# Prologue rework: pre-norm gain applied by token through a PE-broadcast gain row, token-wise transposes and splits, first two weight splits moved to GpSimd

A Trainium2 kernel in raw Bass, reviewed for correctness before it was run.

## The reference

~~~python
import math
import jax, jax.numpy as jnp
from jax import lax
import numpy as np
D_MODEL = 1024
BATCH = 1
SEQ = 512
DEPTH = 1
DEC_BATCH = 8
DEC_SEQ = 8
PAST_LEN = 4096
PAGE_SIZE = 128
GLA_HEADS = 4
GLA_DK = (D_MODEL // 2) // GLA_HEADS
GLA_DV = D_MODEL // GLA_HEADS
GLA_GATE_RANK = 16
GLA_TAU = 16.0
HGRN_EXPAND = 128
HGRN_HEADS = D_MODEL // HGRN_EXPAND
HGRN_DV = D_MODEL // HGRN_HEADS
LB_FLOOR = 1e-20
D_FF = ((8 * D_MODEL // 3 + 255) // 256) * 256
CHUNK = 64
EPS = 1e-6
SPLIT_SIZES = (
    GLA_HEADS * GLA_DK,
    GLA_HEADS * GLA_DK,
    GLA_HEADS * GLA_DV,
    GLA_HEADS * GLA_DV,
    GLA_GATE_RANK,
    HGRN_HEADS * HGRN_EXPAND,
    HGRN_HEADS * HGRN_EXPAND,
    HGRN_HEADS * HGRN_DV,
    HGRN_HEADS * HGRN_DV,
    D_MODEL,
    D_MODEL,
)
D_IN = sum(SPLIT_SIZES)
kernel_name = "gla_hgrn2_parallel_decoder_step"
def rms_norm(x, w):
    xf = x.astype(jnp.float32)
    y = xf * lax.rsqrt(jnp.mean(xf * xf, axis=-1, keepdims=True) + EPS)
    return (y * w.astype(jnp.float32)).astype(x.dtype)
def chunked_gated_linear(q, k, v, log_a, s0):
    B, L, H, dk = q.shape
    dv = v.shape[-1]
    c = math.gcd(L, CHUNK)
    n = L // c
    def to_chunks(t):
        return t.astype(jnp.float32).reshape(B, n, c, H, t.shape[-1]).transpose(1, 0, 3, 2, 4)
    causal = jnp.tril(jnp.ones((c, c), dtype=bool))[None, None, :, :, None]
    def step(S, inp):
        qc, kc, vc, gc = inp
        b = jnp.cumsum(gc, axis=2)
        o_inter = jnp.einsum('bhtk,bhkv->bhtv', qc * jnp.exp(b), S)
        diff = b[:, :, :, None, :] - b[:, :, None, :, :]
        decay = jnp.where(causal, jnp.exp(jnp.where(causal, diff, 0.0)), 0.0)
        scores = jnp.einsum('bhtk,bhsk,bhtsk->bhts', qc, kc, decay)
        o = o_inter + jnp.einsum('bhts,bhsv->bhtv', scores, vc)
        b_last = b[:, :, -1:, :]
        S_new = jnp.exp(b_last[:, :, 0, :])[..., None] * S + jnp.einsum(
            'bhsk,bhsv->bhkv', kc * jnp.exp(b_last - b), vc)
        return S_new, o
    S_fin, o = lax.scan(step, s0.astype(jnp.float32),
                        (to_chunks(q), to_chunks(k), to_chunks(v), to_chunks(log_a)))
    o = o.transpose(1, 0, 3, 2, 4).reshape(B, L, H, dv)
    return o, S_fin
def head_norm_gate(o, w, gate):
    y = o * lax.rsqrt(jnp.mean(o * o, axis=-1, keepdims=True) + EPS) * w.astype(jnp.float32)
    B, L, H, d = o.shape
    g = jax.nn.silu(gate.astype(jnp.float32)).reshape(B, L, H, d)
    return (y * g).reshape(B, L, H * d)
def token_mix(h, w_in_l, w_lr2_l, b_lr_l, gla_onorm_l, log_lb_l, log1m_lb_l,
              hgrn_onorm_l, w_out_l, s_gla, s_hg):
    B, L, _ = h.shape
    split_points = [int(p) for p in np.cumsum(SPLIT_SIZES)[:-1]]
    proj = h @ w_in_l
    (gq, gk, gv, gg, glr, hq, hf, hi, hg, ga, gb) = jnp.split(proj, split_points, axis=-1)
    q = gq.reshape(B, L, GLA_HEADS, GLA_DK) * (GLA_DK ** -0.5)
    k = gk.reshape(B, L, GLA_HEADS, GLA_DK)
    v = gv.reshape(B, L, GLA_HEADS, GLA_DV)
    log_a = jax.nn.log_sigmoid((glr @ w_lr2_l + b_lr_l).astype(jnp.float32)) / GLA_TAU
    log_a = log_a.reshape(B, L, GLA_HEADS, GLA_DK)
    o_gla, s_gla_new = chunked_gated_linear(q, k, v, log_a, s_gla)
    o_gla = head_norm_gate(o_gla, gla_onorm_l, gg)
    z = hf.astype(jnp.float32)
    log_f = jnp.logaddexp(log_lb_l, log1m_lb_l + jax.nn.log_sigmoid(z))
    key = jnp.exp(log1m_lb_l + jax.nn.log_sigmoid(-z))
    q2 = hq.reshape(B, L, HGRN_HEADS, HGRN_EXPAND)
    k2 = key.reshape(B, L, HGRN_HEADS, HGRN_EXPAND)
    lf = log_f.reshape(B, L, HGRN_HEADS, HGRN_EXPAND)
    v2 = hi.reshape(B, L, HGRN_HEADS, HGRN_DV)
    o_hg, s_hg_new = chunked_gated_linear(q2, k2, v2, lf, s_hg)
    o_hg = head_norm_gate(o_hg, hgrn_onorm_l, hg)
    merged = (jax.nn.sigmoid(ga.astype(jnp.float32)) * o_gla
              + jax.nn.sigmoid(gb.astype(jnp.float32)) * o_hg).astype(h.dtype)
    return merged @ w_out_l, s_gla_new, s_hg_new
def swiglu(h, w_ffn_in_l, w_ffn_out_l):
    a, u = jnp.split(h @ w_ffn_in_l, 2, axis=-1)
    return (jax.nn.silu(a) * u) @ w_ffn_out_l
def setup_inputs(seed: int = 0) -> dict:
    key = jax.random.key(seed)
    ks = jax.random.split(key, 16)
    f32 = jnp.float32
    nrm = lambda k, s, sc: jax.random.normal(k, s, f32) * sc
    gain = lambda k, s: 1.0 + 0.05 * jax.random.normal(k, s, f32)
    return {
        "x_prompt": nrm(ks[0], (BATCH, SEQ, D_MODEL), 1.0),
        "x_sample": nrm(ks[1], (DEC_BATCH, DEC_SEQ, D_MODEL), 1.0),
        "state_gla": nrm(ks[2], (DEPTH, DEC_BATCH, GLA_HEADS, GLA_DK, GLA_DV), 0.5),
        "state_hgrn": nrm(ks[3], (DEPTH, DEC_BATCH, HGRN_HEADS, HGRN_EXPAND, HGRN_DV), 0.5),
        "norm_mix_pre": gain(ks[4], (DEPTH, D_MODEL)),
        "norm_mix_post": gain(ks[5], (DEPTH, D_MODEL)),
        "norm_ffn_pre": gain(ks[6], (DEPTH, D_MODEL)),
        "norm_ffn_post": gain(ks[7], (DEPTH, D_MODEL)),
        "w_in": nrm(ks[8], (DEPTH, D_MODEL, D_IN), D_MODEL ** -0.5),
        "gla_w_lr2": nrm(ks[9], (DEPTH, GLA_GATE_RANK, GLA_HEADS * GLA_DK), GLA_GATE_RANK ** -0.5),
        "gla_b_lr": nrm(ks[10], (DEPTH, GLA_HEADS * GLA_DK), 0.1),
        "gla_onorm": gain(ks[11], (DEPTH, GLA_DV)),
        "hgrn_lb": nrm(ks[12], (DEPTH, HGRN_HEADS * HGRN_EXPAND), 0.5),
        "hgrn_onorm": gain(ks[13], (DEPTH, HGRN_DV)),
        "w_out": nrm(ks[14], (DEPTH, D_MODEL, D_MODEL), D_MODEL ** -0.5),
        "w_ffn_in": nrm(jax.random.fold_in(ks[15], 0), (DEPTH, D_MODEL, 2 * D_FF), D_MODEL ** -0.5),
        "w_ffn_out": nrm(jax.random.fold_in(ks[15], 1), (DEPTH, D_FF, D_MODEL), D_FF ** -0.5),
    }
def reference(x_prompt, x_sample, state_gla, state_hgrn, norm_mix_pre, norm_mix_post,
              norm_ffn_pre, norm_ffn_post, w_in, gla_w_lr2, gla_b_lr, gla_onorm,
              hgrn_lb, hgrn_onorm, w_out, w_ffn_in, w_ffn_out):
    sm = jax.nn.softmax(hgrn_lb.astype(jnp.float32), axis=0)
    lb = jnp.cumsum(sm, axis=0) - sm[0:1]
    lb = jnp.clip(lb, 0.0, 1.0 - 1e-6)
    log_lb = jnp.log(jnp.maximum(lb, LB_FLOOR))
    log1m_lb = jnp.log1p(-lb)
    B = x_prompt.shape[0]
    zero_gla = jnp.zeros((B, GLA_HEADS, GLA_DK, GLA_DV), jnp.float32)
    zero_hg = jnp.zeros((B, HGRN_HEADS, HGRN_EXPAND, HGRN_DV), jnp.float32)
    xp, xs = x_prompt, x_sample
    gla_p, gla_s, hg_p, hg_s = [], [], [], []
    for l in range(DEPTH):
        def layer(x, s_gla, s_hg):
            m, s_gla_new, s_hg_new = token_mix(
                rms_norm(x, norm_mix_pre[l]), w_in[l], gla_w_lr2[l], gla_b_lr[l],
                gla_onorm[l], log_lb[l], log1m_lb[l], hgrn_onorm[l], w_out[l], s_gla, s_hg)
            h = x + rms_norm(m, norm_mix_post[l])
            f = swiglu(rms_norm(h, norm_ffn_pre[l]), w_ffn_in[l], w_ffn_out[l])
            return h + rms_norm(f, norm_ffn_post[l]), s_gla_new, s_hg_new
        xp, sgp, shp = layer(xp, zero_gla, zero_hg)
        xs, sgs, shs = layer(xs, state_gla[l], state_hgrn[l])
        gla_p.append(sgp); gla_s.append(sgs); hg_p.append(shp); hg_s.append(shs)
    return (xp, xs, jnp.stack(gla_p), jnp.stack(gla_s), jnp.stack(hg_p), jnp.stack(hg_s))
_drawn_inputs = setup_inputs
def setup_inputs(seed=0):
    import zlib
    import numpy as np
    out = dict(_drawn_inputs(seed))
    spreads = {}
    factors = {}
    for name, (base, spread) in spreads.items():
        noise = np.random.default_rng([zlib.crc32(name.encode()), seed]).standard_normal(out[name].shape)
        drawn = base * np.exp(spread * noise) if base else spread * noise
        out[name] = __import__('jax').numpy.asarray(drawn.astype(out[name].dtype))
    for name, factor in factors.items():
        out[name] = (out[name] * factor).astype(out[name].dtype)
    return out
~~~

## The kernel before

This version passed the check below.

Parts that the change does not touch are left out, as marked.

~~~python
from contextlib import ExitStack
import concourse.bass as bass
import concourse.mybir as mybir
ALU = mybir.AluOpType
ACT = mybir.ActivationFunctionType
F32 = mybir.dt.float32
F32R = mybir.dt.float32r
I32 = mybir.dt.int32
P = 128
D = 1024
KT = D // P
TP, NB, SL = 512, 8, 8
TS = NB * SL
T = TP + TS
HT = T // 2
C = 128
NC = TP // C
NT = NC + 1
GH, HH = 4, 8
GR, DVG = 16, 256
FF = 2816
FT = FF // P
EPS = 1e-6
TAU = 16.0
LEVELS = (1, 2, 4, 8, 16, 32, 64)
NL = len(LEVELS)
G = GH
ENDS = [0]
for _w in (512, 512, 1024, 1024, GR, 1024, 1024, 1024, 1024, 1024, 1024):
    ENDS.append(ENDS[-1] + _w)
GQ, GK, GV, GG, GLR, HQ, HF, HI, HG, GA, GB = ENDS[:-1]
UNITS = [(HF, 256, 0), (HF, 256, 1), (GK, 128, 0), (GQ, 128, 0), (HQ, 256, 0), (HQ, 256, 1),
# ... lines 33 to 35 left out
NU = len(UNITS)
GATE0 = 10
UB = 1 + G * NU
UC = UB + D // P
HALF = D // 2
KPAIRS = FT // 2
ND = 2 * KPAIRS
ORDER = (NC, 0, 1, 2, 3)
OUT_BANK = ((0, 1, 2, 3, 4), (5, 6, 7, 0, 1))
TURN_BANK = (2, 4, 6, 2, 4)
SET = ((6, 7, 2, 3), (0, 1, 4, 5))
F_BANK = {(0, 4): 6, (0, 0): 7, (0, 1): 2, (0, 2): 3, (0, 3): 0, (1, 4): 1, (1, 0): 4, (1, 1): 5, (1, 2): 6, (1, 3): 7}
PRODUCTS = {"m1": ("a11", "b11"), "m2": ("a12", "b21"), "m3": ("s4", "b22"), "m4": ("a22", "t4"),
            "m5": ("s1", "t1"), "m6": ("s2", "t2"), "m7": ("s3", "t3")}
TURN = ("m1", "m6", "m7", "m5", "m2", "m4", "m3")
PAIR_ORDER = ([(0, "m1"), (1, "m1"), (0, "m2"), (1, "m2")] + [(i, m) for i in (0, 1) for m in TURN if m not in ("m1", "m2")]
              + [(i, m) for i in range(2, FT) for m in TURN])
PRODUCT_NO = {im: r for r, im in enumerate(PAIR_ORDER)}
BANK = {"m1": 0, "m2": 0, "m5": 1, "m3": 1, "m6": 2, "m7": 3, "m4": 3}
STARTS = ("m1", "m5", "m6", "m7")
FIRST = {(0, "g2"): 1, (0, "g0"): 2, (0, "g3"): 3, (1, "g0"): 4, (0, "g1"): 5}
FIRST_GROUPS = len(FIRST)
GROUPS = ("g0", "g3", "g2", "g1")
GROUP_OF = {"b11": ("g0", 0), "b21": ("g0", 1), "t2": ("g3", 0), "t4": ("g3", 1), "b22": ("g1", 0), "t1": ("g2", 0), "t3": ("g2", 1)}
LAST_USE = {"g0": "m2", "g3": "m4", "g1": "m3", "g2": "m5"}
X_ORDER = ("a11", "a12", "s2", "s3", "s1", "a22", "s4")
X_PLACE = {"a11": 0, "a12": 1, "a22": 2, "s1": 3, "s2": 4, "s3": 5, "s4": 6}
# ... lines 63 to 72 left out
GSLOT, GOWNER, SPARE = group_slots()
D_SLOTS = (SPARE, GSLOT[FT - 1, "g2"], GSLOT[FT - 1, "g0"], GSLOT[FT - 1, "g3"])
NRAW, NSPL = 2, 3
AFTER = {1: ["decay"], 6: ["diag0", "diag1", "diag2"], 7: ["level0", "v0"], 8: ["level1", "v1"], 9: ["level2", "v2"],
         10: ["level3", "v3"], 11: ["level4"], 12: ["level5"], 13: ["level6"], 14: ["kt0", "kt1"], 15: ["ds0", "ds1"],
         16: ["o0", "o1", "ss0", "o2"], 17: ["ss1", "o3", "ss2", "norm0", "norm1", "norm2", "ss3"]}
STEPS = [s for n in range(NU) for s in AFTER.get(n, [])]
NR = len(STEPS)
STEP = {name: r for r, name in enumerate(STEPS)}
assert NR % 2 == 0
def build(nc, x_prompt, x_sample, state_gla, state_hgrn, norm_mix_pre, norm_mix_post, norm_ffn_pre,
# ... lines 84 to 86 left out
    def sb(name, shape, dt=F32, on=None):
        return (on or keep).enter_context(nc.sbuf_tensor(name, shape, dt))
    def sem(name):
        return keep.enter_context(nc.semaphore(name))
# ... lines 91 to 101 left out
    ps = keep.enter_context(nc.psum_tensor("ps", [P, 8, 512], F32))
    def proj(u):
        return ps[:, 2 * (u % 2):2 * (u % 2) + 2, 0:HT]
    def slot(r):
        return ps[:, 4 + 2 * (r % 2):6 + 2 * (r % 2), :].rearrange("p a b -> p (a b)")
    def halves(ap):
        return ap.rearrange("p (a b) -> p a b", a=2)
    w_raw = [sem(f"w_raw{i}") for i in range(NRAW)]
    w_hi = sem("w_hi")
    w_lo = sem("w_lo")
    unit_done = sem("unit_done")
    unit_free = sem("unit_free")
    step_done = sem("step_done")
    step_free = [sem("step_free0"), sem("step_free1")]
    small = sem("small")
    consts = sem("consts")
    setup = sem("setup")
    x_in = [sem(f"x_in{c}") for c in range(NT)]
    squared = sem("squared")
    scaled = sem("scaled")
    turned = sem("turned")
    x_hi_s = sem("x_hi_s")
    x_lo_s = sem("x_lo_s")
    lb_a = sem("lb_a")
    lb_d = sem("lb_d")
    st_in = sem("st_in")
    st_out = sem("st_out")
    lbj_s = sem("lbj_s")
    z_abs = sem("z_abs")
    l_dve = sem("l_dve")
    l2_act = sem("l2_act")
    qk_in = sem("qk_in")
    lvl = sem("lvl")
    qs = sem("qs")
# ... lines 136 to 161 left out
    def load_unit(eng, u, src, nk=KT):
        eng.dma_start(w_raw_t[:, u % NRAW, 0:nk, :], src).then_inc(w_raw[u % NRAW], 16)
    def rows(t):
        return t.rearrange("p k n -> p (k n)").rearrange("p (a n) -> p a n", a=2)
    def load_out(eng, u):
        half, kp = divmod(u - UB, KT // 2)
        eng.dma_start(rows(w_raw_t[:, u % NRAW, :, :]),
                      wout_v[:, 2 * kp:2 * kp + 2, half * HALF:(half + 1) * HALF]).then_inc(w_raw[u % NRAW], 16)
    def loaded(u, more=0):
        return more * 16 + 16 * (u // NRAW + 1)
    def split_hi(u, nk=KT):
        nc.scalar.activation(w_hi_t[:, u % NSPL, 0:nk, :], w_raw_t[:, u % NRAW, 0:nk, :],
                             ACT.Copy).then_inc(w_hi, 1)
    def split_lo(u, nk=KT):
        nc.vector.tensor_tensor(w_lo_t[:, u % NSPL, 0:nk, :], w_raw_t[:, u % NRAW, 0:nk, :],
                                w_hi_t[:, u % NSPL, 0:nk, :].bitcast(F32), ALU.subtract).then_inc(w_lo, 1)
    def unit_passes(u, out, hi, lo, nk=KT, first=True, last=True, ready=None):
        todo = [(w, x, k) for k in range(nk) for w, x in ((w_lo_t, hi), (w_hi_t, lo), (w_hi_t, hi))]
        for i, (w, x, k) in enumerate(todo):
# ... lines 181 to 190 left out
    A = lambda name, shape, dt=F32: sb(name, shape, dt, sa)
    Z = A("Z", [P, 3, T])
    L4 = A("L4", [P, 4, T])
    T3 = A("T3", [P, 3, T])
    B = A("B", [P, 3, T])
    Q = A("Q", [P, 3, T])
    K = A("K", [P, 3, T])
# ... lines 198 to 215 left out
    pool_w = A("pool_w", [1, 2])
    onm = A("onm", [P, 3])
    lb = A("lb", [P, 6, HH])
    lbj = A("lbj", [P, 2, 2])
    dec = A("dec", [P, 3, NC + NB])
    k_flat = k_t[:, :, :].rearrange("p a b -> p (a b)")
    kblk = [t[:, :, :].rearrange("p a b -> p (a b)")[0:TS, 0:NB * P].rearrange("p (b d) -> p b d", b=NB)
            for t in (T3, B, T3)]
    over, at = {1: Z[:, :, :]}, 0
    for L in (2, 4, 8, 16, 32, 64, 128):
        blocks = (T if L <= SL else TP) // L
        over[L] = B[:, :, :].rearrange("p a b -> p (a b)")[:, at:at + 3 * blocks].rearrange("p (h n) -> p h n", h=3)
        at += 3 * blocks
    assert at <= 3 * T
    xt = [h_t[:, c, :] for c in range(NT)]
    square = v_t[:, :, :].rearrange("p a b -> p (a b)")[:, 0:D]
    sqo = [Z[:, 0, :], Z[:, 1, :], Z[:, 2, :], T3[:, 2, :]]
    head_of = (0, 0, 1, 2)
    def second(ap, L):
        return ap.rearrange("p (n b) -> p n b", b=2 * L)[:, :, L:2 * L]
    block = nc.Block()
    with block:
        @block.sync
        def _(sp):
            for c in range(NT):
                sp.dma_start(xt[c][0:tok(c), :], xp_v[c] if c < NC else xs_v).then_inc(x_in[c], 16)
            load_unit(sp, 0, win_v[:, :, GLR:GLR + P])
            for t, v in ((gain[:, 0, :], norm_mix_pre), (gain[:, 1, :], hgrn_lb),
                         (onm[:, 0:2], gla_onorm), (onm[:, 2:3], hgrn_onorm), (blr4[:, :], gla_b_lr), (wlr4[:, :], gla_w_lr2.rearrange("o r d -> (o r) d"))):
                sp.dma_start(t, v).then_inc(small, 16)
            with nc.sync.Fori(0, G) as j:
                j18 = sp.snap(j * NU)
                for n, (col, width, t) in enumerate(UNITS):
                    first = (j * (width // P) + (col // P + t)) * P + col % P
                    sp.wait_ge(w_lo, j18 + (n + 1))
                    load_unit(sp, n + 1, win_v[:, :, bass.ds(first, P)])
            for u in range(UB, UB + 2):
                sp.wait_ge(w_lo, u)
                load_out(sp, u)
            sp.wait_ge(w_lo, UB + 2)
        @block.gpsimd
        def _(pool):
            n = 0
            def hold(s, value):
                pool.wait_ge(s, value)
                nc.gpsimd.tensor_tensor(pool_w[:, 1:2], pool_w[:, 0:1], pool_w[:, 0:1], ALU.add)
                pool.drain()
            for t in (ident, ones, mask, rowm, pool_w):
                ins = nc.gpsimd.memset(t[:], 0.0 if t is ident else 1.0)
                ins.then_inc(consts, 1)
                n += 1
            pool.wait_ge(consts, n)
            nc.gpsimd.affine_select(out=ident[:], in_=ident[:], compare_op=ALU.not_equal, fill=1.0, base=0,
                                    pattern=[[-1, P]], channel_multiplier=1).then_inc(consts, 1)
            n += 1
            for i, L in enumerate(LEVELS):
                m = mask[:, i, :].rearrange("p (a r) -> p a r", r=L)
                nc.gpsimd.affine_select(out=m, in_=m, compare_op=ALU.is_ge, fill=0.0, base=0,
                                        pattern=[[-2 * L, C // 2 // L], [0, L]], channel_multiplier=1).then_inc(consts, 1)
                n += 1
                pool.wait_ge(consts, n)
                nc.gpsimd.affine_select(out=m, in_=m, compare_op=ALU.is_ge, fill=0.0, base=L - 1,
                                        pattern=[[2 * L, C // 2 // L], [0, L]], channel_multiplier=-1).then_inc(consts, 1)
                n += 1
            nc.gpsimd.affine_select(out=rowm[:], in_=rowm[:], compare_op=ALU.is_ge, fill=0.0, base=0,
                                    pattern=[[-SL, NB]], channel_multiplier=1).then_inc(consts, 1)
            n += 1
            pool.wait_ge(consts, n)
            nc.gpsimd.affine_select(out=rowm[:], in_=rowm[:], compare_op=ALU.is_ge, fill=0.0, base=SL - 1,
                                    pattern=[[SL, NB]], channel_multiplier=-1).then_inc(consts, 1)
            n += 1
            assert n == CONSTS, n
            pool.wait_ge(turned, KT)
            def load_states(j):
                pool.dma_start(ssg[:, :, :], head(gla_v(state_gla), j)).then_inc(st_in, 16)
                for i in range(2):
                    pool.dma_start(ssh[:, :, i, :], head(hgrn_v(state_hgrn), 2 * j + i)).then_inc(st_in, 16)
            def store_states(j, heads=2):
                hold(sp_s, j * 2 + 2)
                pool.dma_start(gla_prompt.rearrange("o b h k v -> k (o b h) v")[:, bass.ds(j, 1), :],
                               sp_t[:, NC - 1:NC, 0:DVG]).then_inc(st_out, 16)
                pool.dma_start(hgrn_prompt.rearrange("o b h k v -> k (o b h) v")[:, bass.ds(2 * j, 2), :],
                               sp_t[:, NC - 1, DVG:2 * DVG].rearrange("k (h v) -> k h v", h=2)).then_inc(st_out, 16)
                hold(ss_s, j * 4 + 2)
                pool.dma_start(head(gla_v(gla_sample), j), ssg[:, :, :]).then_inc(st_out, 16)
                for i in range(heads):
                    hold(ss_s, j * 4 + (3 + i))
                    pool.dma_start(head(hgrn_v(hgrn_sample), 2 * j + i), ssh[:, :, i, :]).then_inc(st_out, 16)
            load_states(0)
            with nc.gpsimd.Fori(0, G - 1) as j:
                store_states(j)
                hold(st_out, j * 80 + 80)
                load_states(j + 1)
            store_states(G - 1, 1)
        @block.scalar
        def _(act):
            scratch = act.alloc_register("act_scratch")
            act.reg_mov(scratch, 0)
            act.preload_act_table_set("natural_log_exp_and_others")
            act.wait_ge(setup, SETUP)
            for c in range(NT):
                act.wait_ge(x_in[c], 16)
                act.activation(square[0:tok(c), :], xt[c][0:tok(c), :], ACT.Square, accum_out=stat[0:tok(c), 0, c:c + 1])
                act.drain()
            act.activation(stat[:, 1, :], stat[:, 0, :], ACT.Ln, scale=1.0 / D, bias=eps_c[:, :])
            act.drain()
            act.activation(stat[:, 1, :], stat[:, 1, :], ACT.Exp, scale=-0.5).then_inc(squared, 1)
            for u in range(2):
                act.wait_ge(w_raw[u % NRAW], loaded(u))
                split_hi(u)
            for k in range(KT):
                if k == 0:
                    act.wait_ge(small, 16 * 6)
                act.wait_ge(turned, k + 1)
                act.activation(x_hi[:, k, :], turn_slot(ps, k)[:, 0:T], ACT.Copy, scale=gain[:, 0, k:k + 1]).then_inc(x_hi_s, 1)
            act.wait_ge(w_raw[2 % NRAW], loaded(2))
            split_hi(2)
            act.wait_ge(lb_d, 1)
            act.activation(lb[:, 1, :], lb[:, 1, :], ACT.Exp).then_inc(lb_a, 1)
            act.wait_ge(lb_d, 2)
            act.activation(lb[:, 5, :], lb[:, 5, :], ACT.Ln, scale=-1.0, bias=one_c[:, :]).then_inc(lb_a, 1)
            act.wait_ge(unit_done, 1)
            act.activation(halves(glr[:, :]), proj(0)[0:GR], ACT.Copy).then_inc(unit_free, 1)
            with nc.scalar.Fori(0, G) as j:
                j18 = act.snap(j * NU)
                jr = act.snap(j * NR)
                hold = lambda s, v: held(act, scratch, s, v)
                def step(name):
                    hold(step_done, jr + (STEP[name] + 1))
                def freed(ins, name):
                    ins.then_inc(step_free[STEP[name] % 2], 1)
                def evacuate(n):
                    hold(unit_done, j18 + (n + 2))
                    src = proj(n + 1)
                    if n < 2:
                        if n == 0:
                            hold(merged_s, j + 1)
                        act.activation(halves(Z[:, 1 + n, :]), src, ACT.Copy).then_inc(unit_free, 1)
                    elif n == 2:
                        act.activation(halves(K[:, 0, :]), src, ACT.Copy).then_inc(unit_free, 1)
                    elif n < 6:
                        act.activation(halves(Q[:, n - 3, :]), src, ACT.Copy,
                                       scale=float(P) ** -0.5 if n == 3 else 1.0).then_inc(unit_free, 1)
                    elif n < GATE0:
                        act.activation(halves(Gt[:, n - 6, :]), src, ACT.Copy).then_inc(unit_free, 1)
                    elif n % 2 == 0:
                        hold(gate_s, j * 4 + ((n - GATE0) // 2 + 1))
                        act.activation(halves(E2[:, 0, :]), src, ACT.Sigmoid).then_inc(unit_free, 1)
                    else:
                        act.activation(halves(E2[:, 1, :]), src, ACT.Sigmoid)
                        act.activation(halves(Gt[:, (n - GATE0) // 2, :]), src, ACT.Copy).then_inc(unit_free, 1)
                def spread(h):
                    for b in range(NB):
# ... lines 369 to 382 left out
                for n in range(NU):
# ... lines 384 to 390 left out
                    if n == 2:
# ... lines 392 to 399 left out
                        act.drain()
                        act.activation(T3[:, :, :], T3[:, :, :], ACT.Ln, bias=one_c[:, :]).then_inc(z_abs, 1)
                    if n == 4:
                        hold(l_dve, j + 1)
# ... lines 404 to 436 left out
                for h in range(3):
# ... lines 438 to 440 left out
                    act.drain()
                    act.activation(Z[:, h, :], Z[:, h, :], ACT.Exp, scale=-0.5).then_inc(rst, 1)
            act.wait_ge(unit_done, UB)
            act.wait_ge(merged_s, G)
            for k in range(KT - 2):
                act.activation(x_hi[:, k, :], merged[:, k, :], ACT.Copy).then_inc(m_hi, 1)
        @block.vector
        def _(dve):
            dve.memset(eps_c[:, :], EPS)
            dve.memset(one_c[:, :], 1.0)
            dve.memset(stat[:, :, :], 1.0).then_inc(setup, 1)
            dve.drain().then_inc(w_lo, 1)
            dve.drain().then_inc(unit_free, 1)
            dve.drain().then_inc(step_free[0], 1)
            dve.drain().then_inc(step_free[1], 1)
            dve.drain().then_inc(gate_s, 1)
            dve.drain().then_inc(merged_s, 1)
            dve.wait_ge(squared, 1)
            for c in range(NT):
                dve.tensor_scalar(xt[c][0:tok(c), :], xt[c][0:tok(c), :], stat[0:tok(c), 1, c:c + 1], None, ALU.mult).then_inc(scaled, 1)
            dve.wait_ge(small, 16 * 6)
            for k in range(KT):
                dve.wait_ge(x_hi_s, k + 1)
                dve.scalar_tensor_tensor(x_lo[:, k, :], turn_slot(ps, k)[:, 0:T], gain[:, 0, k:k + 1],
                                         x_hi[:, k, :].bitcast(F32), ALU.mult, ALU.subtract).then_inc(x_lo_s, 1)
                if k in (KT - 4, KT - 1):
                    u = (KT - 4, KT - 1).index(k)
                    dve.wait_ge(w_hi, u + 1)
                    split_lo(u)
            dve.wait_ge(w_hi, 3)
            split_lo(2)
            dve.tensor_tensor(lb[:, 1, :], gain[:, 1, :], gain[:, 1, :], ALU.subtract).then_inc(lb_d, 1)
            dve.wait_ge(lb_a, 1)
            dve.reciprocal(lb[:, 2, :], lb[:, 1, :])
            dve.drain()
            dve.tensor_tensor(lb[:, 1, :], lb[:, 1, :], lb[:, 2, :], ALU.mult)
            dve.drain()
            dve.tensor_tensor(lb[:, 3, :], lb[:, 1, :], lb[:, 1, :], ALU.subtract)
            dve.drain()
            dve.tensor_scalar(lb[:, 5, :], lb[:, 3, :], 0.0, 1.0 - 1e-6, ALU.max, ALU.min)
            dve.drain()
            dve.tensor_scalar(lb[:, 4, :], lb[:, 5, :], 1e-20, None, ALU.max).then_inc(lb_d, 1)
            dve.wait_ge(lb_a, 2)
            dve.wait_ge(consts, CONSTS)
            with nc.vector.Fori(0, G) as j:
                j18 = dve.snap(j * NU)
# ... lines 487 to 503 left out
                def level_next(i):
                    step(f"level{i}")
                    L = LEVELS[i]
# ... lines 507 to 521 left out
                def level_take(i):
# ... lines 523 to 525 left out
                    L = LEVELS[i]
# ... lines 527 to 551 left out
                def gate(t):
# ... lines 553 to 555 left out
                    dve.scalar_tensor_tensor(Gt[:, t, :], Gt[:, t, :], onm[:, min(t, 2):min(t, 2) + 1], E2[:, 0, :],
                                             ALU.mult, ALU.mult).then_inc(gate_s, 1)
                dve.tensor_copy(wlr[:, :], wlr4[:, bass.ds(j * P, P)]).then_inc(lbj_s, 1)
                dve.tensor_copy(blr[:, :], blr4[:, bass.ds(j, 1)]).then_inc(lbj_s, 1)
# ... lines 560 to 562 left out
                for n in range(NU):
                    if 8 <= n < 8 + NL:
                        level_next(n - 8)
                    dve.wait_ge(w_hi, j18 + (n + 4))
                    split_lo(n + 3)
                    if n == 3:
                        dve.wait_ge(z_abs, j + 1)
                        dve.scalar_tensor_tensor(L4[:, 0:3, :], Z[:, :, :], 0.0, T3[:, :, :], ALU.min, ALU.subtract)
                        dve.drain()
                        dve.tensor_tensor(K[:, 1:3, :], L4[:, 1:3, :], Z[:, 1:3, :], ALU.subtract).then_inc(l_dve, 1)
                    if n == 5:
                        dve.wait_ge(l2_act, j + 1)
# ... lines 575 to 578 left out
                    if n == 7:
                        diagonal(0)
                        diagonal(1)
                        diagonal(2)
                        dve.tensor_tensor(Q[:, :, :], Q[:, :, :], Z[:, :, :], ALU.mult).then_inc(lvl, 1)
                    if 8 <= n < 8 + NL:
                        level_take(n - 8)
# ... lines 586 to 620 left out
                gate(3)
                dve.drain()
                for d in range(4):
                    dve.wait_ge(o_sq, j * 4 + (d + 1))
                    dve.tensor_tensor(L4[:, d, :], L4[:, d, :], Gt[:, d, :], ALU.mult)
                dve.drain()
                dve.wait_ge(rst, j * 3 + 1)
                dve.tensor_tensor(L4[:, 0:2, :], L4[:, 0:2, :], Z[:, 0:1, :].broadcast_to([P, 2, T]), ALU.mult)
                dve.wait_ge(rst, j * 3 + 3)
                dve.tensor_tensor(L4[:, 2:4, :], L4[:, 2:4, :], Z[:, 1:3, :], ALU.mult)
                dve.drain()
                dve.tensor_tensor(merged[:, bass.ds(2 * j, 2), :], L4[:, 0:2, :], L4[:, 2:4, :], ALU.add).then_inc(merged_s, 1)
                sample_states(3)
        @block.tensor
        def _(pe):
            pe.wait_ge(consts, CONSTS)
            for k in range(KT):
                if k >= 4:
                    pe.wait_ge(x_lo_s, k - 3)
                for c in range(NT):
                    if k == 0:
                        pe.wait_ge(scaled, c + 1)
                    m = nc.tensor.transpose(turn_slot(ps, k)[:, c * P:c * P + tok(c)], xt[c][0:tok(c), k * P:(k + 1) * P],
                                            ident[0:tok(c), 0:tok(c)])
                m.then_inc(turned, 1)
            pe.wait_ge(w_lo, 2)
            pe.wait_ge(x_lo_s, KT - 3)
            unit_passes(0, proj(0), xh, xl, ready=lambda k: pe.wait_ge(x_lo_s, k + 1)).then_inc(unit_done, 1)
            with nc.tensor.Fori(0, G) as j:
                j18 = pe.snap(j * NU)
                jh = pe.snap(j * (NR // 2))
                def taken(name):
                    pe.wait_ge(step_free[STEP[name] % 2], jh + (STEP[name] // 2 + 1))
                def do_step(name):
                    r = STEP[name]
                    s = slot(r)
                    taken(name)
                    if name == "decay":
                        pe.wait_ge(lbj_s, j * 4 + 4)
                        for q in range(2):
                            m = nc.tensor.matmul(s[:, q * 512:q * 512 + HT], wlr[:, :], glr[:, q * HT:(q + 1) * HT], start=True, stop=True)
                    elif name[0] == "v":
                        d = int(name[1:])
# ... lines 664 to 678 left out
                    elif name[:5] == "level":
                        i = int(name[5:])
                        L = LEVELS[i]
# ... lines 682 to 738 left out
                for n in range(NU):
                    pe.wait_ge(unit_free, j18 + (n + 1))
                    pe.wait_ge(w_lo, j18 + (n + 3))
                    unit_passes(n + 1, proj(n + 1), xh, xl).then_inc(unit_done, 1)
                    for name in AFTER.get(n, []):
                        do_step(name)
# ... lines 745 to 892 left out
    XM = TP - HT
    with nc.Block() as block:
        @block.sync
        def _(sp):
            def load_pair(i, u, first):
                sp.dma_start(raw_pair(i)[:, u, :, :], wf1_v[:, :, first:first + P]).then_inc(pair_raw[i % 2], 16)
            def load_rows(n):
                half, kp = divmod(n, KPAIRS)
                sp.dma_start(rows(w_raw_t[:, n % NRAW, :, :]),
                             wf2_v[:, 2 * kp:2 * kp + 2, half * HALF:(half + 1) * HALF]).then_inc(d_raw[n % NRAW], 16)
            sp.dma_start(head(hgrn_v(hgrn_sample), HH - 1), last_head).then_inc(st_last, 16)
            for u in range(UB + 2, UC):
# ... lines 905 to 910 left out
            for c in range(NT):
                sp.dma_start(h_t[0:tok(c), c, :], xp_v[c] if c < NC else xs_v).then_inc(h_in[c], 16)
            sp.dma_start(g_pre, norm_ffn_pre.partition_broadcast(P).rearrange("p o d -> p (o d)")).then_inc(g_pre_in, 16)
            sp.wait_ge(m_lo, KT)
# ... lines 915 to 941 left out
        @block.gpsimd
        def _(pool):
            for a in range(2):
                nc.gpsimd.tensor_copy(pack[a][:, :, 0:TS], merged[:, 4 * a:4 * a + 4, TP:T]).then_inc(pack_hi, 1)
            for i, g in FIRST:
                if (i, g) == (0, "g0"):
                    pool.wait_ge(unit_done, UB + 3)
                if (i, g) == (0, "g3"):
                    pool.wait_ge(out_done, NT)
                if (i, g) == (1, "g0"):
                    pool.wait_ge(out_done, 2 * NT)
                pool.wait_ge(pair_raw[i % 2], 32)
                if g == "g2":
                    pool.wait_ge(t_s, 3)
                nc.gpsimd.tensor_copy(group(i, g, True), group_raw(i, g)).then_inc(first_hi, 1)
            pool.wait_ge(x_tok, 3)
            for x in ("a11", "a12"):
                nc.gpsimd.tensor_copy(operand(x, True), x_raw[x]).then_inc(a_hi, 1)
            for i, t in enumerate(ORDER):
                n = tok(t)
                pool.wait_ge(y_scaled, i + 1)
                nc.gpsimd.tensor_tensor(f_half[0:n, t, :], f_half[0:n, t, :], h_t[0:n, t, 0:HALF], ALU.add).then_inc(y_front, 1)
        @block.scalar
        def _(act):
            for k in range(KT - 2, KT):
                act.activation(x_hi[:, k, :], merged[:, k, :], ACT.Copy).then_inc(m_hi, 1)
            for u in range(UB + 2, UC):
                act.wait_ge(w_raw[u % NRAW], loaded(u))
                if u < UB + 4:
                    act.wait_ge(unit_done, u - 2)
                elif u == UC - 1:
                    act.wait_ge(unit_done, UB + 2)
# ... lines 974 to 1114 left out
        def _(dve):
            for k in range(KT):
                dve.wait_ge(m_hi, k + 1)
                dve.tensor_tensor(x_lo[:, k, :], merged[:, k, :], x_hi[:, k, :].bitcast(F32), ALU.subtract).then_inc(m_lo, 1)
            def group_lo(i, g):
                if (i, g) in FIRST:
# ... lines 1121 to 1123 left out
                dve.tensor_tensor(group(i, g, False), group_raw(i, g), group(i, g, True).bitcast(F32),
                                  ALU.subtract).then_inc(first_lo if (i, g) in FIRST else g_lo, 1)
            def weight_sums(i):
                q = raw_pair(i).rearrange("p u (s k) n -> p (u s) k n", s=2)
                dve.wait_ge(pair_raw[i % 2], 32 * (i // 2 + 1))
                dve.tensor_tensor(w_sums[:, 0:2, :, :], q[:, 2:4, :, :], q[:, 0:3:2, :, :], ALU.subtract).then_inc(t_s, 1)
                dve.drain()
                dve.tensor_tensor(w_sums[:, 2, :, :], q[:, 3, :, :], w_sums[:, 0, :, :], ALU.subtract).then_inc(t_s, 1)
                dve.drain()
                dve.tensor_tensor(w_sums[:, 3, :, :], q[:, 1, :, :], w_sums[:, 2, :, :], ALU.subtract).then_inc(t_s, 1)
            def operand_lo(x):
                src = x_raw[x] if x in x_raw else sums[x]
                dve.tensor_tensor(operand(x, False), src, operand(x, True).bitcast(F32), ALU.subtract).then_inc(xs_lo, 1)
            for a in range(2):
                dve.wait_ge(pack_hi, a + 1)
                dve.tensor_tensor(pack[a][:, :, TS:2 * TS], merged[:, 4 * a:4 * a + 4, TP:T],
                                  pack[a][:, :, 0:TS].bitcast(F32), ALU.subtract).then_inc(pack_lo, 1)
            for u in range(UB + 2, UC):
                dve.wait_ge(w_hi, u + 1)
                dve.tensor_tensor(out_w(u, False), rows(w_raw_t[:, u % NRAW, :, :]), out_w(u, True).bitcast(F32), ALU.subtract).then_inc(w_lo, 1)
            def half_gain(half, c, out, done):
                n = tok(c)
# ... lines 1146 to 1151 left out
                else:
                    dve.wait_ge(m_sq, NT * half + c + 1)
                dve.tensor_tensor(out, src[0:n, :], g_post[0:n, half * HALF:(half + 1) * HALF], ALU.mult).then_inc(done, 1)
            def normed(c):
                n = tok(c)
                dve.wait_ge(h_rms, c + 1)
                dve.scalar_tensor_tensor(hn[0:n, c % 3, :], h_t[0:n, c, :], stat[0:n, 1, c:c + 1], g_pre[0:n, :],
                                         ALU.mult, ALU.mult).then_inc(hn_s, 1)
            dve.wait_ge(g_post_in, 16)
            for c in range(NT):
                half_gain(0, c, m_half0[0:tok(c), c, :], m_zero)
            for c in range(NT):
# ... lines 1164 to 1174 left out
                dve.scalar_tensor_tensor(h_t[0:n, c, HALF:D], back, stat[0:n, 1, c:c + 1], h_t[0:n, c, HALF:D],
                                         ALU.mult, ALU.add).then_inc(h_s, 1)
                if c == 0:
                    dve.wait_ge(g_pre_in, 16)
# ... lines 1179 to 1214 left out
            def gated(i):
                dve.wait_ge(sig_s, i + 1)
                dve.tensor_tensor(fa[:, i % 2, :], fa[:, i % 2, :], fs, ALU.mult)
                dve.drain()
                dve.tensor_tensor(a32[:, i, :], fa[:, i % 2, :], fu[:, i % 2, :], ALU.mult).then_inc(act_s, 1)
            def upper_sum(i):
                dve.wait_ge(m1_s, i + 1)
# ... lines 1222 to 1233 left out
            def rows_lo(n):
                dve.wait_ge(d_hi, n + 1)
                dve.tensor_tensor(d_ring(n, False), w_raw_t[:, n % NRAW, :, :], d_ring(n, True).bitcast(F32), ALU.subtract).then_inc(d_lo, 1)
            def act_lo(n):
                for kk in range(2):
                    k, t = 2 * (n % KPAIRS) + kk, act_tile(n, kk)
                    dve.wait_ge(k_hi, 2 * n + kk + 1)
                    dve.tensor_tensor(t[:, T + TS:2 * T], a32[:, k, 0:TP], t[:, 0:TP].bitcast(F32), ALU.subtract).then_inc(k_lo, 1)
                    dve.tensor_tensor(t[:, T:T + TS], a32[:, k, TP:T], t[:, TP:T].bitcast(F32), ALU.subtract).then_inc(k_lo, 1)
            upper_sum(0)
            dve.wait_ge(xs_hi, 4)
            operand_lo("a22")
            lower_sum(0)
            dve.tensor_tensor(sums["s4"], x_raw["a12"], sums["s2"], ALU.subtract).then_inc(s_rest, 1)
            lower_right(0)
            group_lo(1, "g3")
# ... lines 1250 to 1278 left out
            def first_half():
                for i, t in enumerate(ORDER):
                    n = tok(t)
                    if t == NC:
                        dve.wait_ge(s_lo, 1)
                        dve.tensor_tensor(f_half[0:n, t, :], f_bank(0, t)[0:n, :], f_two[0:n, 1, :], ALU.add).then_inc(s_sum, 1)
                        dve.wait_ge(sq_s, 1)
                        dve.tensor_tensor(f_half[0:n, t, :], f_half[0:n, t, :], g_last[0:n, 0:HALF], ALU.mult).then_inc(f_free, 1)
                    else:
                        dve.wait_ge(sq_s, i + 1)
                        dve.tensor_tensor(f_half[:, t, :], f_bank(0, t), g_last[:, 0:HALF], ALU.mult).then_inc(f_free, 1)
            def second_half():
                for i, t in enumerate(ORDER):
# ... lines 1292 to 1295 left out
                    dve.wait_ge(sq_s, NT + i + 1)
                    dve.tensor_tensor(stat[0:n, 0, t:t + 1], part[0:n, 0, t:t + 1], part[0:n, 1, t:t + 1], ALU.add).then_inc(sum_s, 1)
                    src = f_bank(1, t) if t < NC else f_two[:, 0, :]
                    dve.tensor_tensor(f_back[t][0:n, :], src[0:n, :], g_last[0:n, HALF:D], ALU.mult)
                    dve.drain()
                    dve.wait_ge(y_rms, i + 1)
                    dve.scalar_tensor_tensor(f_back[t][0:n, :], f_back[t][0:n, :], stat[0:n, 1, t:t + 1], h_t[0:n, t, HALF:D],
                                             ALU.mult, ALU.add).then_inc(y_back, 1)
            dve.wait_ge(g_in, 16)
            for n in range(ND):
# ... lines 1306 to 1312 left out
        def _(pe):
# ... lines 1314 to 1336 left out
            for u in range(UB, UB + 4):
# ... lines 1338 to 1340 left out
                for c in range(NT):
# ... lines 1342 to 1346 left out
                    elif c == NC:
                        ins.then_inc(unit_done, 1)
            for c in range(NT):
                if c >= 3:
# ... lines 1351 to 1359 left out
            def do_product(i, m):
# ... lines 1361 to 1363 left out
                if i == 0:
                    pe.wait_ge(xs_lo, X_ORDER.index(x) + 1)
                if m in STARTS:
                    if i < 2 and m == "m1":
# ... lines 1368 to 1414 left out
                    if n == KPAIRS and t == 3:
                        pe.wait_ge(f_free, 2)
                    m = tile(n, t, (0, 1), n % KPAIRS == 0, n == KPAIRS - 1)
                    if i == NT - 1:
                        m.then_inc(d_done, 1)
                    elif n == KPAIRS - 1:
                        m.then_inc(f_done, 1)
            pe.wait_ge(d_lo, ND)
            pe.wait_ge(k_lo, 4 * ND)
            for i, t in enumerate(ORDER):
                tile(ND - 2, t, (0, 1), False, False)
                tile(ND - 1, t, (0, 1), False, True).then_inc(f_done, 1)
    keep.close()
CONSTS = 5 + 1 + 2 * NL + 2
SETUP = 1
def turn_slot(ps, k):
    return ps[:, 2 * (k % 4):2 * (k % 4) + 2, :].rearrange("p a b -> p (a b)")
_INS = ["x_prompt", "x_sample", "state_gla", "state_hgrn", "norm_mix_pre", "norm_mix_post", "norm_ffn_pre",
        "norm_ffn_post", "w_in", "gla_w_lr2", "gla_b_lr", "gla_onorm", "hgrn_lb", "hgrn_onorm", "w_out",
        "w_ffn_in", "w_ffn_out"]
_BY_FEATURE = ("norm_mix_pre", "gla_b_lr", "gla_onorm", "hgrn_lb", "hgrn_onorm")
_OUTS = [((1, 512, 1024), "float32"), ((8, 8, 1024), "float32"), ((1, 1, 4, 128, 256), "float32"),
         ((1, 8, 4, 128, 256), "float32"), ((1, 1, 8, 128, 128), "float32"), ((1, 8, 8, 128, 128), "float32")]
def kernel(**inputs):
    import numpy as _np
    import concourse.bacc as _bacc
    from concourse import mybir as _mybir
    from concourse.bass_utils import run_bass_kernel_spmd as _run
    nc = _bacc.Bacc("TRN2", target_bir_lowering=False, num_devices=1)
    arrays, args = {}, []
    for name in _INS:
        a = inputs[name]
# ... lines 1447 to 1450 left out
        args.append(nc.dram_tensor(f"in_{name}_dram", a.shape, _mybir.dt.from_np(a.dtype), kind="ExternalInput").ap())
    for i, (shape, dtype) in enumerate(_OUTS):
        dt = _mybir.dt.from_np(_np.dtype(dtype))
        args.append(nc.dram_tensor(f"out_{i}_dram", shape, dt, kind="ExternalOutput").ap())
# ... lines 1455 to 1458 left out
~~~

## The change

The prologue now normalises, scales, transposes and splits x one token tile at a time, so the engines form a pipeline instead of waiting for all five tiles. The pre-norm gain is turned into a row on every partition by multiplying a ones matrix with diagonal gain blocks on TensorE. VectorE then applies the rms factor and the gain in one instruction before the transposes. ScalarE is relieved of the high parts of weight units 0 and 1, which GpSimd now copies.

~~~diff
--- before.py
+++ after.py
@@ -116,8 +116,11 @@
     small = sem("small")
     consts = sem("consts")
     setup = sem("setup")
     x_in = [sem(f"x_in{c}") for c in range(NT)]
+    gain_in = sem("gain_in")
+    gain_diag = sem("gain_diag")
+    gain_row = sem("gain_row")
     squared = sem("squared")
     scaled = sem("scaled")
     turned = sem("turned")
     x_hi_s = sem("x_hi_s")
@@ -227,8 +230,14 @@
         over[L] = B[:, :, :].rearrange("p a b -> p (a b)")[:, at:at + 3 * blocks].rearrange("p (h n) -> p h n", h=3)
         at += 3 * blocks
     assert at <= 3 * T
     xt = [h_t[:, c, :] for c in range(NT)]
+    gains = L4[:, :, :].rearrange("p a b -> p (a b)")[:, 0:D].rearrange("p (k n) -> p k n", k=KT)
+    gain_rows = ps[:, 6:8, :].rearrange("p a b -> p (a b)")
+    def turned_x(c):
+        return ps[:, 2 * (c % 3):2 * (c % 3) + 2, :].rearrange("p a b -> p (a b)").rearrange("p (k t) -> p k t", k=KT)[:, :, 0:tok(c)]
+    def tokens(c):
+        return slice(c * P, c * P + tok(c))
     square = v_t[:, :, :].rearrange("p a b -> p (a b)")[:, 0:D]
     sqo = [Z[:, 0, :], Z[:, 1, :], Z[:, 2, :], T3[:, 2, :]]
     head_of = (0, 0, 1, 2)
     def second(ap, L):
@@ -236,12 +245,13 @@
     block = nc.Block()
     with block:
         @block.sync
         def _(sp):
+            sp.dma_start(gain[:, 0, :], norm_mix_pre).then_inc(gain_in, 16)
             for c in range(NT):
                 sp.dma_start(xt[c][0:tok(c), :], xp_v[c] if c < NC else xs_v).then_inc(x_in[c], 16)
             load_unit(sp, 0, win_v[:, :, GLR:GLR + P])
-            for t, v in ((gain[:, 0, :], norm_mix_pre), (gain[:, 1, :], hgrn_lb),
+            for t, v in ((gain[:, 1, :], hgrn_lb),
                          (onm[:, 0:2], gla_onorm), (onm[:, 2:3], hgrn_onorm), (blr4[:, :], gla_b_lr), (wlr4[:, :], gla_w_lr2.rearrange("o r d -> (o r) d"))):
                 sp.dma_start(t, v).then_inc(small, 16)
             with nc.sync.Fori(0, G) as j:
                 j18 = sp.snap(j * NU)
@@ -267,8 +277,12 @@
             pool.wait_ge(consts, n)
             nc.gpsimd.affine_select(out=ident[:], in_=ident[:], compare_op=ALU.not_equal, fill=1.0, base=0,
                                     pattern=[[-1, P]], channel_multiplier=1).then_inc(consts, 1)
             n += 1
+            pool.wait_ge(consts, n)
+            pool.wait_ge(gain_in, 16)
+            for k in range(KT):
+                nc.gpsimd.tensor_scalar(gains[:, k, :], ident[:], gain[:, 0, k:k + 1], None, ALU.mult).then_inc(gain_diag, 1)
             for i, L in enumerate(LEVELS):
                 m = mask[:, i, :].rearrange("p (a r) -> p a r", r=L)
                 nc.gpsimd.affine_select(out=m, in_=m, compare_op=ALU.is_ge, fill=0.0, base=0,
                                         pattern=[[-2 * L, C // 2 // L], [0, L]], channel_multiplier=1).then_inc(consts, 1)
@@ -284,9 +298,12 @@
             nc.gpsimd.affine_select(out=rowm[:], in_=rowm[:], compare_op=ALU.is_ge, fill=0.0, base=SL - 1,
                                     pattern=[[SL, NB]], channel_multiplier=-1).then_inc(consts, 1)
             n += 1
             assert n == CONSTS, n
-            pool.wait_ge(turned, KT)
+            for u in range(2):
+                pool.wait_ge(w_raw[u % NRAW], loaded(u))
+                nc.gpsimd.tensor_copy(w_hi_t[:, u % NSPL, :, :], w_raw_t[:, u % NRAW, :, :]).then_inc(w_hi, 1)
+            pool.wait_ge(turned, NT)
             def load_states(j):
                 pool.dma_start(ssg[:, :, :], head(gla_v(state_gla), j)).then_inc(st_in, 16)
                 for i in range(2):
                     pool.dma_start(ssh[:, :, i, :], head(hgrn_v(state_hgrn), 2 * j + i)).then_inc(st_in, 16)
@@ -312,23 +329,22 @@
             scratch = act.alloc_register("act_scratch")
             act.reg_mov(scratch, 0)
             act.preload_act_table_set("natural_log_exp_and_others")
             act.wait_ge(setup, SETUP)
-            for c in range(NT):
-                act.wait_ge(x_in[c], 16)
-                act.activation(square[0:tok(c), :], xt[c][0:tok(c), :], ACT.Square, accum_out=stat[0:tok(c), 0, c:c + 1])
-                act.drain()
-            act.activation(stat[:, 1, :], stat[:, 0, :], ACT.Ln, scale=1.0 / D, bias=eps_c[:, :])
-            act.drain()
-            act.activation(stat[:, 1, :], stat[:, 1, :], ACT.Exp, scale=-0.5).then_inc(squared, 1)
-            for u in range(2):
-                act.wait_ge(w_raw[u % NRAW], loaded(u))
-                split_hi(u)
-            for k in range(KT):
-                if k == 0:
-                    act.wait_ge(small, 16 * 6)
-                act.wait_ge(turned, k + 1)
-                act.activation(x_hi[:, k, :], turn_slot(ps, k)[:, 0:T], ACT.Copy, scale=gain[:, 0, k:k + 1]).then_inc(x_hi_s, 1)
+            for i in range(NT + 2):
+                if i < NT:
+                    n = tok(i)
+                    act.wait_ge(x_in[i], 16)
+                    act.activation(square[0:n, :], xt[i][0:n, :], ACT.Square, accum_out=stat[0:n, 0, i:i + 1])
+                    act.drain()
+                    act.activation(stat[0:n, 1, i:i + 1], stat[0:n, 0, i:i + 1], ACT.Ln, scale=1.0 / D, bias=eps_c[0:n, :])
+                    act.drain()
+                    act.activation(stat[0:n, 1, i:i + 1], stat[0:n, 1, i:i + 1], ACT.Exp, scale=-0.5).then_inc(squared, 1)
+                if i >= 2:
+                    c = i - 2
+                    act.wait_ge(turned, c + 1)
+                    act.activation(x_hi[:, :, tokens(c)], turned_x(c), ACT.Copy).then_inc(x_hi_s, 1)
+            act.wait_ge(small, 16 * 5)
             act.wait_ge(w_raw[2 % NRAW], loaded(2))
             split_hi(2)
             act.wait_ge(lb_d, 1)
             act.activation(lb[:, 1, :], lb[:, 1, :], ACT.Exp).then_inc(lb_a, 1)
@@ -454,20 +470,23 @@
             dve.drain().then_inc(step_free[0], 1)
             dve.drain().then_inc(step_free[1], 1)
             dve.drain().then_inc(gate_s, 1)
             dve.drain().then_inc(merged_s, 1)
-            dve.wait_ge(squared, 1)
-            for c in range(NT):
-                dve.tensor_scalar(xt[c][0:tok(c), :], xt[c][0:tok(c), :], stat[0:tok(c), 1, c:c + 1], None, ALU.mult).then_inc(scaled, 1)
-            dve.wait_ge(small, 16 * 6)
-            for k in range(KT):
-                dve.wait_ge(x_hi_s, k + 1)
-                dve.scalar_tensor_tensor(x_lo[:, k, :], turn_slot(ps, k)[:, 0:T], gain[:, 0, k:k + 1],
-                                         x_hi[:, k, :].bitcast(F32), ALU.mult, ALU.subtract).then_inc(x_lo_s, 1)
-                if k in (KT - 4, KT - 1):
-                    u = (KT - 4, KT - 1).index(k)
-                    dve.wait_ge(w_hi, u + 1)
-                    split_lo(u)
+            dve.wait_ge(gain_row, 1)
+            for i in range(NT + 2):
+                if i < NT:
+                    n = tok(i)
+                    dve.wait_ge(squared, i + 1)
+                    dve.scalar_tensor_tensor(xt[i][0:n, :], xt[i][0:n, :], stat[0:n, 1, i:i + 1], gain_rows[0:n, :],
+                                             ALU.mult, ALU.mult).then_inc(scaled, 1)
+                if i >= 2:
+                    c = i - 2
+                    dve.wait_ge(x_hi_s, c + 1)
+                    dve.tensor_tensor(x_lo[:, :, tokens(c)], turned_x(c), x_hi[:, :, tokens(c)].bitcast(F32), ALU.subtract).then_inc(x_lo_s, 1)
+                if i >= NT - 1 and i <= NT:
+                    dve.wait_ge(w_hi, i - NT + 2)
+                    split_lo(i - NT + 1)
+            dve.wait_ge(small, 16 * 5)
             dve.wait_ge(w_hi, 3)
             split_lo(2)
             dve.tensor_tensor(lb[:, 1, :], gain[:, 1, :], gain[:, 1, :], ALU.subtract).then_inc(lb_d, 1)
             dve.wait_ge(lb_a, 1)
@@ -632,21 +651,24 @@
                 dve.tensor_tensor(merged[:, bass.ds(2 * j, 2), :], L4[:, 0:2, :], L4[:, 2:4, :], ALU.add).then_inc(merged_s, 1)
                 sample_states(3)
         @block.tensor
         def _(pe):
-            pe.wait_ge(consts, CONSTS)
+            pe.wait_ge(gain_diag, KT)
             for k in range(KT):
-                if k >= 4:
-                    pe.wait_ge(x_lo_s, k - 3)
-                for c in range(NT):
-                    if k == 0:
-                        pe.wait_ge(scaled, c + 1)
-                    m = nc.tensor.transpose(turn_slot(ps, k)[:, c * P:c * P + tok(c)], xt[c][0:tok(c), k * P:(k + 1) * P],
-                                            ident[0:tok(c), 0:tok(c)])
+                m = nc.tensor.matmul(gain_rows[:, k * P:(k + 1) * P], ones[:, :], gains[:, k, :], start=True, stop=True)
+            m.then_inc(gain_row, 1)
+            for c in range(NT):
+                n = tok(c)
+                pe.wait_ge(scaled, c + 1)
+                if c >= 3:
+                    pe.wait_ge(x_lo_s, c - 2)
+                for k in range(KT):
+                    m = nc.tensor.transpose(turned_x(c)[:, k, :], xt[c][0:n, k * P:(k + 1) * P], ident[0:n, 0:n])
                 m.then_inc(turned, 1)
             pe.wait_ge(w_lo, 2)
-            pe.wait_ge(x_lo_s, KT - 3)
-            unit_passes(0, proj(0), xh, xl, ready=lambda k: pe.wait_ge(x_lo_s, k + 1)).then_inc(unit_done, 1)
+            pe.wait_ge(x_lo_s, NT)
+            pe.wait_ge(consts, CONSTS)
+            unit_passes(0, proj(0), xh, xl).then_inc(unit_done, 1)
             with nc.tensor.Fori(0, G) as j:
                 j18 = pe.snap(j * NU)
                 jh = pe.snap(j * (NR // 2))
                 def taken(name):
@@ -1426,10 +1448,8 @@
                 tile(ND - 1, t, (0, 1), False, True).then_inc(f_done, 1)
     keep.close()
 CONSTS = 5 + 1 + 2 * NL + 2
 SETUP = 1
-def turn_slot(ps, k):
-    return ps[:, 2 * (k % 4):2 * (k % 4) + 2, :].rearrange("p a b -> p (a b)")
 _INS = ["x_prompt", "x_sample", "state_gla", "state_hgrn", "norm_mix_pre", "norm_mix_post", "norm_ffn_pre",
         "norm_ffn_post", "w_in", "gla_w_lr2", "gla_b_lr", "gla_onorm", "hgrn_lb", "hgrn_onorm", "w_out",
         "w_ffn_in", "w_ffn_out"]
 _BY_FEATURE = ("norm_mix_pre", "gla_b_lr", "gla_onorm", "hgrn_lb", "hgrn_onorm")
~~~

## The check

The check is the build for the chip, then a run in the instruction-level simulator with its race detector on. The run must end, and the outputs must be finite and agree with the reference within bounds. The ways it can end:

A. it passes
B. a data race: two accesses to the same memory (SBUF, PSUM or DRAM) that nothing orders, a PSUM bank conflict among them
C. a semaphore race: a wait that different increments can meet, or an increment or clear that is not ordered with a wait and can change what the wait sees
D. deadlock or hang: instructions wait on each other for ever, whether the build finds the cycle, the simulator stops, or the run times out
E. NaN or inf turns up in an output or on the way
F. wrong values: finite, but they differ from the reference by more than the check allows
G. a read of memory that was never written or still holds another tile's data, or an access out of bounds
H. the build refuses the kernel: no space, an operand or instruction that the hardware rules do not allow, or a check of the builder such as low-precision accumulation
I. the chip stops the program with an error

## The review, before the run

**`w_hi` (highest risk).** This semaphore used to be raised by ScalarE alone, in unit order. GpSimd now raises it for units 0 and 1: `nc.gpsimd.tensor_copy(w_hi_t[:, u % NSPL, :, :], ...).then_inc(w_hi, 1)`. ScalarE raises it from `split_hi(2)` on. VectorE still reads the count as "units 0..v-1 are split": `dve.wait_ge(w_hi, i - NT + 2)`, which is 1 at i=4 and 2 at i=5, and later 3.

What orders the increments:
- `split_hi(2)` waits for `w_raw[2]`. SP loads unit 2 after `w_lo >= 2`, which is VectorE's initial drain plus `split_lo(0)`.
- `split_lo(0)` waits for `w_hi >= 1`. The ScalarE increment therefore follows GpSimd's unit 0 copy, and the first wait has one meaning.
- Nothing ties `split_hi(2)` to GpSimd's unit 1 copy. ScalarE's other waits are `setup`, `x_in`, `turned` up to 5 and `small`. The PE chain behind `turned` needs `gain_diag`, `scaled` and `x_lo_s` up to 2, all available without unit 1's copy. VectorE issues `split_lo(0)` at i=4, before its wait for 2.

So `w_hi >= 2` can be met by {unit 0, unit 1} or by {unit 0, unit 2}. In the second case `split_lo(1)` reads `w_hi_t[:, 1]` before GpSimd has written it. `w_hi >= 3` inherits the doubt: `split_lo(1)` lets unit 3 load, and `split_hi(3)` can supply the third count. In practice the unit 2 DMA and ScalarE's work probably make it late, but that is timing, not order. The second block counts GpSimd's copies on separate semaphores (`first_hi`, `a_hi`, `pack_hi`). This is the place that deserves the least trust.

**Deadlock.** Traced for NT=5. `scaled` reaches 5 at VectorE's i=4 before any `w_hi` wait. PE tile 3 needs `x_lo_s >= 1` (i=2) and tile 4 needs 2 (i=3). ScalarE's lag of two matches VectorE's. Unit 1 loads on the initial `w_lo` count, so GpSimd is fed. No cycle.

**Counts.** `small` is now 5 DMAs, and both visible waits use 80. `gain_diag` is 8 against `KT`. `squared`, `scaled`, `turned`, `x_hi_s` and `x_lo_s` each reach 5. `consts` is 5+1+14+2=22, and PE waits for it before `unit_passes(0, ...)`.

**Gain row.** GpSimd waits for its own `consts` increment and `gain_in` before it reads `ident` and `gain`. That also covers the `ones` memset. `ones^T @ diag(gain)` gives feature k*128+n in column n on each partition, matching the by-feature layout. Eight 128-column results fill banks 6 and 7, four per bank. Each start clears bits and not data, as the Trainium skill's page "PSUM — Partial Sum Buffer" states. The dtype and shape of `ones` are not shown; a [128,128] float32 tile is expected.

**PSUM.** Tiles rotate over bank pairs 0-1, 2-3 and 4-5. Reuse by tiles 3 and 4 waits for `x_lo_s` of tiles 0 and 1, which follows ScalarE's read. `gain_rows` is read for the last time before `scaled` reaches 5. Slots 4-7 and `proj(0)` are written after `x_lo_s >= NT`. No collision found.

**SBUF.** `gains` takes 1024 of 2304 columns of `L4`; PE's reads precede `gain_row`, which VectorE awaits. `square` is rewritten after drains. The `stat` columns are distinct, and Ln and Exp are separated by drains. `xt` is scaled in place after `squared` for its tile. GpSimd's state loads wait for all transposes.

**Legality and numerics.** The scaling instruction has one PSUM tensor input, which is allowed. Three-dimensional views match at tok=128 and 64. The high part is rounded and subtracted from the same PSUM value. Multiplying by the gain before the transpose changes nothing material.

A 14%, B 8%, C 70%, D 2%, E 1%, F 1%, G 1%, H 3%, I 0%.

Forecast: C.

## The result

The version failed with a semaphore race.

~~~text
SemaphoreRace: Activation (I-473) increments semaphore 102:w_hi from 2 to 3 and is not ordered after DVE (I-912)'s wait for it >= 2, which can be met by Pool (I-330) (incremented it to 2) and also by this update: on hardware the wait may pass after either.
~~~

## The repair

A later version passed the same check. Against the failing version:

~~~diff
--- before.py
+++ after.py
@@ -339,18 +339,19 @@
                     act.activation(stat[0:n, 1, i:i + 1], stat[0:n, 0, i:i + 1], ACT.Ln, scale=1.0 / D, bias=eps_c[0:n, :])
                     act.drain()
                     act.activation(stat[0:n, 1, i:i + 1], stat[0:n, 1, i:i + 1], ACT.Exp, scale=-0.5).then_inc(squared, 1)
                 if i >= 2:
                     c = i - 2
                     act.wait_ge(turned, c + 1)
                     act.activation(x_hi[:, :, tokens(c)], turned_x(c), ACT.Copy).then_inc(x_hi_s, 1)
             act.wait_ge(small, 16 * 5)
             act.wait_ge(w_raw[2 % NRAW], loaded(2))
+            act.wait_ge(w_lo, 3)
             split_hi(2)
             act.wait_ge(lb_d, 1)
             act.activation(lb[:, 1, :], lb[:, 1, :], ACT.Exp).then_inc(lb_a, 1)
             act.wait_ge(lb_d, 2)
             act.activation(lb[:, 5, :], lb[:, 5, :], ACT.Ln, scale=-1.0, bias=one_c[:, :]).then_inc(lb_a, 1)
             act.wait_ge(unit_done, 1)
             act.activation(halves(glr[:, :]), proj(0)[0:GR], ACT.Copy).then_inc(unit_free, 1)
             with nc.scalar.Fori(0, G) as j:
                 j18 = act.snap(j * NU)
~~~

## Why

**The fault.** `w_hi` is used as a plain count: the value v is read as "weight units 0 to v-1 have their high part". That holds while one in-order engine raises it in unit order. Before the change ScalarE did so with `split_hi(0)`, `split_hi(1)` and `split_hi(2)`.

The change hands units 0 and 1 to GpSimd, `nc.gpsimd.tensor_copy(w_hi_t[:, u % NSPL, :, :], w_raw_t[:, u % NRAW, :, :]).then_inc(w_hi, 1)`, and leaves `split_hi(2)` on ScalarE. Two engines now raise the same semaphore.

**How the message comes about.** NT is 5, so VectorE's `dve.wait_ge(w_hi, i - NT + 2)` asks for 1 at i=4 and for 2 at i=5. In the simulated run GpSimd's second copy took the count to 2, and `split_hi(2)` took it from 2 to 3. The checker asks whether that last increment had to come after VectorE's wait for 2.

The only chain that leads from a wait on `w_hi` to `split_hi(2)` is this one:

- ScalarE waits for `w_raw[2 % NRAW]`.
- SP loads unit 2 at n=1 of the first trip, after `sp.wait_ge(w_lo, j18 + (n + 1))`, that is `w_lo >= 2`.
- `w_lo` reaches 2 with the initial drain and `split_lo(0)`.
- `split_lo(0)` follows `w_hi >= 1`, GpSimd's unit 0 copy.

The chain ends at unit 0. GpSimd's unit 1 copy and VectorE's wait for 2 are both outside it. A legal order is therefore unit 0 on GpSimd, `split_lo(0)`, unit 2 loaded, `split_hi(2)`, with the count at 2 and unit 1 not yet copied. `split_lo(1)` would then subtract whatever `w_hi_t[:, 1]` held. The simulated order was the good one; the checker reports that nothing enforces it.

**The repair.** One line is added, `act.wait_ge(w_lo, 3)`, just before `split_hi(2)`. VectorE alone raises `w_lo` here: 1 by the drain, 2 by `split_lo(0)`, 3 by `split_lo(1)`. VectorE issues `split_lo(1)` after its wait for `w_hi >= 2`, so ScalarE's increment now comes after that wait, and only GpSimd's two copies can satisfy it.

This cures the order and does not merely quiet the check. The third count can only be ScalarE's unit 2, and later units again come from one engine in order. The wait for 3 was not in doubt even before the repair: ScalarE's increments after `split_hi(2)` follow its `act.wait_ge(lb_d, 1)`, and VectorE first raises `lb_d` after `dve.wait_ge(w_hi, 3)`, so all three of units 0, 1 and 2 are needed to meet it.

The new wait closes no cycle. By then ScalarE has issued all five `x_hi` activations, and `split_lo(1)` at i=5 needs nothing later from ScalarE than `x_hi_s >= 4`; its `w_hi` wait is met by GpSimd's copies, which do not wait for ScalarE. The price is that ScalarE may idle until `split_lo(1)` has finished.

The rest of the change, namely the gain row, the token-wise transposes, the moved `consts` wait and the split of `small` into `gain_in`, stands untouched in the version that passed and has no part in the failure.

**Not settled.** No run shows the bad order happening, so how close it comes in time is unknown. A separate semaphore for GpSimd's two copies, with VectorE's waits split to match, should also remove the ambiguity (not run).

## On a chip

It could do harm: if `split_hi(2)` finished before GpSimd's unit 1 copy, VectorE could pass its wait for 2, compute the low part of unit 1 from stale or unwritten bytes, and the projection could come out wrong; nothing in the code would report it. This rests on the code and on the Trainium skill's page "Trainium Architecture — The Big Picture", which states that the engines run in parallel and synchronise only through semaphores. The unit 2 load that must come in between probably makes the bad order unlikely, and no chip run is shown.

## The review in hindsight

The review was right, in letter and in cause. One side remark did not hold: `split_hi(3)` cannot supply the third count, because ScalarE first waits for `lb_d >= 1`, which VectorE raises after its wait for `w_hi >= 3`. The deciding step was to ask, for each value of `w_hi`, which sets of increments can produce it now that two engines raise it. It then followed ScalarE's `split_hi(2)` back through `w_raw[2 % NRAW]`, SP's load and `w_lo >= 2`, and found that the chain stops at `split_lo(0)`. The sentence "So `w_hi >= 2` can be met by {unit 0, unit 1} or by {unit 0, unit 2}" is what the tool reported, with the same engines and the same wait.

It also kept timing apart from order: the unit 2 DMA probably makes ScalarE late, and the review did not accept that as a guarantee. The places it closed, such as the PSUM rotation, the gain row and the deadlock trace, are unchanged in the version that passed.

## What to carry to other kernels

When part of a stream of work moves to another engine but keeps its old counting semaphore, list for every wait all the sets of increments that can reach its value. A count of v means "the first v items are done" only if no later item's increment can land while one of the first v is still missing; look for what ensures that, such as one engine that completes in order, or a wait at the hand-over. At the hand-over, make the first increment of the engine that takes over the count wait for something that follows the last increment of the engine before it, or that follows each consumer's last wait on the counts of that engine. A DMA in between that is usually slow enough is not an order.
